# A change to a kernel

A Trainium2 kernel in raw Bass. Each change is traced through the code before it is run; then its result is given, and at the end why.

## The inputs

From the reference program:

~~~python
D_MODEL = 1024
BATCH = 1
SEQ = 512
DEPTH = 1
DEC_BATCH = 8
DEC_SEQ = 8
PAST_LEN = 4096
PAGE_SIZE = 128
N_META = 16
MLA_HEADS = 8
MLA_NOPE = 64
MLA_ROPE = 32
MLA_V = 64
MLA_KV_LORA = 256
MLA_Q_LORA = 768
MLA_SCALE = (MLA_NOPE + MLA_ROPE) ** -0.5
DSA_HEADS = 8
DSA_HEAD_DIM = 64
DSA_SCALE = DSA_HEAD_DIM ** -0.5
IDX_HEADS = 8
IDX_DIM = 64
TOPK_MAX = 256
D_FF = 2816
CONV_W = 3
ROPE_THETA = 10000.0
EPS = 1e-6
Q_BLOCK = 128
NEG_INF = -1e30
MIX_SIZES = (MLA_Q_LORA, MLA_KV_LORA, MLA_ROPE,
             DSA_HEADS * DSA_HEAD_DIM, DSA_HEADS * DSA_HEAD_DIM, DSA_HEADS * DSA_HEAD_DIM,
             IDX_HEADS * IDX_DIM, IDX_DIM, IDX_HEADS, D_MODEL, D_MODEL)
D_IN = (MLA_Q_LORA + MLA_KV_LORA + MLA_ROPE + 3 * DSA_HEADS * DSA_HEAD_DIM
        + IDX_HEADS * IDX_DIM + IDX_DIM + IDX_HEADS + 2 * D_MODEL)
kernel_name = 'mla_dsa_gated_hybrid_step'
~~~

The reference program's inputs, by name, type and shape:

~~~text
x_prompt: float32 [1, 512, 1024]
x_sample: float32 [8, 8, 1024]
cache_mla_ckv: float32 [1, 320, 128, 256]
cache_mla_kpe: float32 [1, 320, 128, 32]
cache_dsa_k: float32 [1, 320, 128, 8, 64]
cache_dsa_v: float32 [1, 320, 128, 8, 64]
cache_idx_k: float32 [1, 320, 128, 64]
state_ffn_conv: float32 [1, 8, 2, 2816]
page_table: int32 [8, 32]
meta_tokens: float32 [16, 1024]
norm1_g: float32 [1, 1024]
w_in: float32 [1, 1024, 5224]
g_q: float32 [1, 768]
g_kv: float32 [1, 256]
w_uq: float32 [1, 768, 8, 96]
w_uk: float32 [1, 256, 8, 64]
w_uv: float32 [1, 256, 8, 64]
w_br_a: float32 [1, 512, 1024]
w_br_b: float32 [1, 512, 1024]
w_o: float32 [1, 1024, 1024]
norm2_g: float32 [1, 1024]
w_ffn_g: float32 [1, 1024, 2816]
w_ffn_u: float32 [1, 1024, 2816]
ffn_conv_w: float32 [1, 3, 2816]
ffn_conv_b: float32 [1, 2816]
w_ffn_d: float32 [1, 2816, 1024]
final_g: float32 [1024]
~~~

## The kernel

This version passes the check below. Parts that the changes do not touch are left out, as marked.

~~~python
from contextlib import ExitStack
import numpy as np
import concourse.bass as bass
import concourse.mybir as mybir
F32 = mybir.dt.float32
I32 = mybir.dt.int32
U32 = mybir.dt.uint32
ACT = mybir.ActivationFunctionType
ALU = mybir.AluOpType
AX = mybir.AxisListType
D = 1024
KD = D // 128
NP = 528
NM = 16
NB = 8
NT = 8
NS = NB * NT
H = 8
# ... lines 19 to 34 left out
NCOL = 592
# ... lines 36 to 60 left out
    def sem(self, signal):
        name = SHARED.get(signal, signal)
        if name not in self.sems:
            self.sems[name] = self.ctx.enter_context(self.nc.semaphore(name))
        return self.sems[name]
    def tick(self, signal, *key, by=1):
        name = SHARED.get(signal, signal)
        self.count[name] = self.count.get(name, 0) + by
        assert (signal, *key) not in self.now or not key, (signal, key)
        self.now[(signal, *key)] = self.count[name]
        self.last.sem, self.last.value = self.sem(signal), self.count[name]
        return by
    def upto(self, signal, *key):
        return 1 if self.values is None else self.values[(signal, *key)]
# ... lines 75 to 79 left out
class Region:
    def __init__(self, mem, start, end):
        self.mem, self.at, self.end = mem, start, end
    def take(self, *shape, dtype=F32):
        n = int(np.prod(shape))
        assert self.at + n <= self.end, ("SBUF", shape, self.at + n - self.end)
        v = self.mem[:, self.at:self.at + n]
        self.at += n
        if dtype is not F32:
            v = v.bitcast(dtype)
        if len(shape) == 2:
            v = v.rearrange("p (a b) -> p a b", a=shape[0])
        elif len(shape) == 3:
            v = v.rearrange("p (a b c) -> p a b c", a=shape[0], b=shape[1])
        elif len(shape) == 4:
            v = v.rearrange("p (a b c d) -> p a b c d", a=shape[0], b=shape[1], c=shape[2])
        return v
def token_cols(m):
    return slice(128 * m, 128 * m + TW[m])
def trunk(nc, I, O, scratch, events):
    ctx = ExitStack()
    with ctx:
        S = Signals(nc, ctx, events)
        sem, tick, upto, same, last = S.sem, S.tick, S.upto, S.same, S.last
        mem = ctx.enter_context(nc.sbuf_tensor("mem", [128, 53200], F32))
        PS = ctx.enter_context(nc.psum_tensor("PS", [128, 8, 512], F32))
        K = Region(mem, 0, 31000)
# ... lines 107 to 113 left out
        gqc = K.take(6)
        g2c = K.take(KD)
# ... lines 116 to 122 stand in the diff
        qT, kT, vm = K.take(H, NCOL), K.take(H, NP), K.take(5, 512)
        lent_end = K.at
        qiT, kiT = K.take(4, NCOL), K.take(NCOL)
        qb_at = K.at
        qbT, kbT, vb = K.take(4, NCOL), K.take(4, NCOL), K.take(5, 512)
# ... lines 128 to 131 left out
        picked = K.take(TOPK_S, dtype=U32)
        picked_at = K.take(TOPK_S)
        picked_up = K.take(TOPK_S, dtype=U32)
        picked_at_up = K.take(TOPK_S)
        causal8 = K.take(8)
        pages_q = K.take(NPG, dtype=I32)
        same_b = K.take(8)
        A = Region(mem, K.at, 53200)
        hT = A.take(KD, NCOL)
        ckvT = A.take(2, NCOL)
# ... lines 142 to 147 left out
        ta, tb = A.take(512), A.take(512)
        gkv = A.take(KVL)
        wuk = A.take(2, 512)
# ... lines 151 to 189 left out
        row_no = mem[:, picks_at + ROW:picks_at + ROW + 128].bitcast(U32).rearrange("p (a b) -> p a b", a=2)
        kq_no = mem[:, picks_at + ROW + 128:picks_at + ROW + 256].bitcast(U32)
# ... lines 192 to 194 left out
        s_sel, head_max, head_sum = S2.take(H, 128 + NS), S2.take(8), S2.take(8)
        C = Region(mem, K.at, rows_at)
# ... lines 197 to 204 stand in the diff
        kpeT = [C2.take(8, 128), C.take(8, 128)]
        row_scores = [C.take(ROW) for _ in range(2)]
# ... lines 207 to 215 left out
        low, up, keep, page_f, off_f = (R.take(TOPK_S) for _ in range(5))
        offset = R.take(TOPK_S, dtype=U32)
# ... lines 218 to 250 left out
        cqT = mem[:, qb_at:qb_at + 6 * NCOL].rearrange("p (a b) -> p a b", a=6)
        junk = flat(vm)[:, 0:1024]
# ... lines 253 to 259 stand in the diff
        uq_w = [[uq_4[:, k, 384 * j:384 * j + 384] for j in range(2)] for k in range(4)]
        uq_w += [[flat(ql_s)[:, 384 * j:384 * j + 384] for j in range(2)]]
        uq_w += [[w_ring[:, j, 4096:4480] for j in range(2)]]
        slot_of = {"qi": 0, "sm": 1, "c0": 0, "c1": 1, "qb": 1, "kb": 0, "vb": 1, "g0": 0, "g1": 1, "g2": 0,
                   "g3": 1}
        gate_tiles = [(j, 4 * n + f) for n in range(2) for j in range(2) for f in range(4)]
        units += [("gt", i) for i in range(len(gate_tiles))]
        gate_out = ckvT
        banks, before = {}, {}
        user, n = [None] * 4, 0
        for u in units:
            banks[u], before[u] = [], []
            for _ in range({"cq": 2, "uq": 2, "wt": 0, "gt": 2}.get(u[0], 1)):
# ... lines 273 to 276 left out
        def turns_of(u):
            kind, m = u
            if kind not in ("qi", "sm", "cq", "uq", "wt", "qb", "kb"):
# ... lines 280 to 315 left out
        def load_x(sp, m):
            dst = x_all[:, m, :]
            if m == 0:
                sp.dma_start(dst[0:NM], I["meta_tokens"]).then_inc(sem(f"x_in{m}"), tick(f"x_in{m}", by=16))
                sp.dma_start(dst[NM:128], I["x_prompt"][0, 0:128 - NM, :]).then_inc(
                    sem(f"x_in{m}"), tick(f"x_in{m}", m, by=16))
            elif m < 4:
                sp.dma_start(dst, I["x_prompt"][0, 128 * m - NM:128 * m + 128 - NM, :]).then_inc(
                    sem(f"x_in{m}"), tick(f"x_in{m}", m, by=16))
            else:
                sp.dma_start(dst[0:NS], I["x_sample"].rearrange("b t d -> (b t) d")).then_inc(
                    sem(f"x_in{m}"), tick(f"x_in{m}", by=16))
                sp.dma_start(dst[NS:NS + 16], I["x_prompt"][0, 512 - NM:528 - NM, :]).then_inc(
# ... lines 329 to 334 left out
        def load_w(sp, name):
            w = I["w_in"][0].rearrange("(k p) n -> p k n", p=128)
            if name == "uq":
                src = I["w_uq"][0].rearrange("(k p) h n -> p k (h n)", p=128)
                sp.dma_start(uq_4, src[:, 0:4, :]).then_inc(sem("w_uq_in"), tick("w_uq_in", by=16))
                sp.dma_start(flat(ql_s)[:, 0:768], src[:, 4, :]).then_inc(sem("w_uq_in"), tick("w_uq_in", by=16))
# ... lines 341 to 354 left out
        def store_rows(gp, src, to_p, to_s, m, name):
            tp = rows2(to_p[0, 0])
            if m < 4:
                gp.dma_start(tp[128 * m:128 * m + 128, :], src).then_inc(
                    sem(f"stored_{name}_p" + (str(m) if name == "kb" else "")),
                    tick(f"stored_{name}_p" + (str(m) if name == "kb" else ""), m, by=16))
            else:
                gp.dma_start(tp[512:528, :], src[NS:NS + 16]).then_inc(
                    sem(f"stored_{name}_p" + (str(m) if name == "kb" else "")),
                    tick(f"stored_{name}_p" + (str(m) if name == "kb" else ""), m, by=16))
                gp.dma_start(rows3(to_s[0]), src[0:NS]).then_inc(sem(f"stored_{name}_s"), tick(f"stored_{name}_s", m, by=16))
        def act_unit(act, u):
            kind, m = u
            if kind in ("qi", "uq", "qb", "kb", "wt"):
# ... lines 369 to 375 left out
            elif kind == "cq":
# ... lines 377 to 381 left out
                    sem("c_squared"), tick("c_squared", m))
                act.wait_ge(sem("c_mean"), upto("c_mean", m))
# ... lines 384 to 393 stand in the diff
                    sem("unit_act"), tick("unit_act", *u))
            elif kind == "vm":
                r = slice(0, 128 if m < 4 else 16)
                act.copy(vm[r, m, :], PS[r, b[0], :]).then_inc(sem("unit_act"), tick("unit_act", *u))
            elif kind == "vb":
                r = slice(0, TW[m])
                act.copy(vb[r, m, :], PS[r, b[0], :]).then_inc(sem("unit_act"), tick("unit_act", *u))
            elif kind == "gt":
                if m >= 2:
                    act.wait_ge(sem(f"gates_stored{m % 2}"), upto(f"gates_stored{m % 2}", m - 2))
                act.activation(gate_out[:, m % 2, 0:UP_A], PS[:, b[0], 0:UP_A], ACT.Sigmoid)
                act.activation(gate_out[:, m % 2, UP_A:NCOL], PS[:, b[1], 0:UP_B], ACT.Sigmoid).then_inc(
                    sem("unit_act"), tick("unit_act", *u))
        def act_turn(act, key):
# ... lines 408 to 441 left out
            ins.then_inc(sem("turned_act"), tick("turned_act", *key))
# ... lines 443 to 452 left out
        def dve_unit(dve, link, u):
# ... lines 454 to 483 left out
            elif kind == "cq":
# ... lines 485 to 489 left out
                dve.tensor_scalar(small[r, 32 + 2 * m:33 + 2 * m], small[r, 32 + 2 * m:33 + 2 * m], 1.0 / KVL,
                                         EPS, ALU.mult, ALU.add).then_inc(
# ... lines 492 to 519 left out
        def wait_unit_read(pe, u):
            kind, m = u
            if kind in ("qi", "qb", "kb"):
                pe.wait_ge(sem("b_roped"), upto("b_roped", *u))
            elif kind == "sm":
                pe.wait_ge(sem("unit_dve"), upto("unit_dve", *u))
                pe.wait_ge(sem("wi_scaled"), upto("wi_scaled", m))
            elif kind == "cq":
                pe.wait_ge(sem("latent_normed"), upto("latent_normed", m))
            elif kind == "uq":
                pe.wait_ge(sem("q_roped"), upto("q_roped", m, 1))
            else:
                pe.wait_ge(sem("unit_act"), upto("unit_act", *u))
        def pe_unit(pe, u):
# ... lines 534 to 549 left out
            if kind in ("qi", "qb", "kb", "vb"):
# ... lines 551 to 561 left out
            elif kind == "uq":
                pe.wait_ge(sem("w_uq_in"), upto("w_uq_in", "uq"))
                pe.wait_ge(sem("turned_act"), upto("turned_act", "cq", m, 1))
                for j in range(2):
                    for k in range(6):
                        ins = pe.matmul(PS[0:n, b[j], 0:384], cqT[:, k, cols], uq_w[k][j], start=k == 0, stop=k == 5)
            elif kind == "wt":
                return
# ... lines 570 to 581 stand in the diff
                pe.wait_ge(sem("turned_act"), upto("turned_act", "uq", 4, 1))
                for h in range(H):
                    ins = pe.matmul(PS[:, b[0], 64 * h:64 * h + 64], wukT[0:64, h, 128 * m:128 * m + 128],
                                    qT[0:64, h, 512:512 + NS], start=True, stop=True)
            elif kind == "vm":
# ... lines 587 to 589 left out
                ins = groups(0, wuv, 2, ckvT, 512)
            elif kind == "gt":
# ... lines 592 to 597 left out
                                        start=k == 0, stop=k == KD - 1)
            ins.then_inc(sem("product"), tick("product", *u))
# ... lines 600 to 606 stand in the diff
            for k in range(4):
                if b < NB:
# ... lines 609 to 619 left out
        sturn_no = {key: i for i, key in enumerate(sturns)}
        latent_users = [k for k in sturns if k[0] == "c"]
        latT_no = {key: i for i, key in enumerate(latent_users)}
# ... lines 623 to 626 left out
        def wait_stored(eng, name):
            if name == "kb":
                for m in range(NTILE):
# ... lines 630 to 640 stand in the diff
                wait_stored(eng, name)
                eng.wait_ge(sem(f"stored_{name}_s"), upto(f"stored_{name}_s", 4))
        def pe_sturn(pe, key, srcs, width, right=None):
# ... lines 644 to 647 left out
            for n, src in enumerate(srcs):
                k, w = src.shape
                if right is None:
# ... lines 651 to 653 left out
            ins.then_inc(sem("sturned"), tick("sturned", key))
        def act_sturn(act, key, dst, src):
            act.wait_ge(sem("sturned"), upto("sturned", key))
            if key in latT_no and latT_no[key] >= 8:
                act.wait_ge(sem("keysT_used"), upto("keysT_used", latent_users[latT_no[key] - 8]))
            act.copy(dst, src).then_inc(sem("sturn_out"), tick("sturn_out", key))
        def new_rows(b):
            return slice(32 * (b % 4), 32 * (b % 4) + NT)
        def raw_slot(n):
            return slots[n % 8]
# ... lines 664 to 679 left out
        def pe_index(pe):
            def dots(n):
# ... lines 682 to 689 left out
                first, second = ikT[:, 2 * (no % 2), :], ikT[:, 2 * (no % 2) + 1, :]
# ... lines 691 to 710 left out
            pe.wait_ge(sem("turned_act"), upto("turned_act", "sm", 3, 0))
# ... lines 712 to 714 left out
            pe.wait_ge(sem("turned_act"), upto("turned_act", "sm", 4, 0))
# ... lines 716 to 744 left out
        def dve_index(dve, link):
# ... lines 746 to 769 left out
            dve.tensor_tensor(pick_scores[HI, HALF:ROW], PS[HI, 7, 0:NT], causal8[HI], ALU.add).then_inc(
# ... lines 771 to 784 left out
        def gp_index_loads(gp, batches):
            ik_rows = I["cache_idx_k"].rearrange("l n (q r) d -> (l n q) (r d)", q=4)
            gp.wait_ge(sem("index_ready"), upto("index_ready"))
            for b in batches:
                if b == 1:
                    gp.wait_ge(sem("x_squared"), upto("x_squared", NTILE - 1))
                if b >= 5:
                    gp.wait_ge(sem("ik_turned"), upto("ik_turned", (b - 5, 1), 1))
# ... lines 793 to 813 stand in the diff
            sp.dma_start(scratch["qT"], flat(qT)[0:96]).then_inc(sem("heads_stored"), tick("heads_stored", by=16))
            sp.wait_ge(sem("unit_act"), upto("unit_act", "kl", 0))
            sp.dma_start(scratch["kT"], flat(kT)[0:96]).then_inc(sem("heads_stored"), tick("heads_stored", by=16))
            sp.wait_ge(sem("unit_act"), upto("unit_act", "vm", 4))
            sp.dma_start(scratch["vm"][:, 0:2048], flat(vm)[:, 0:2048]).then_inc(
                sem("heads_stored"), tick("heads_stored", by=16))
            sp.dma_start(scratch["vm"][0:16, 2048:2560], flat(vm)[0:16, 2048:2560]).then_inc(
                sem("heads_stored"), tick("heads_stored", by=16))
        def sp_gates(sp):
            for b in range(NB):
                sp.dma_start(pages_q[8 * b:8 * b + 8, :], I["page_table"][b].partition_broadcast(8)).then_inc(
                    sem("tables_in"), tick("tables_in", by=16))
            for i, (j, ft) in enumerate(gate_tiles):
                sp.wait_ge(sem("unit_act"), upto("unit_act", "gt", i))
                sp.dma_start(scratch["gates"][:, j, ft, :], gate_out[:, i % 2, :]).then_inc(
# ... lines 829 to 834 stand in the diff
                    sp.dma_start(picked_at_up[0:NS], picked_at[NS:128]).then_inc(
# ... lines 836 to 841 stand in the diff
                    sem("lat_new_in"), tick("lat_new_in", by=16))
            sp.wait_ge(sem("q_b_stored"), upto("q_b_stored", 0))
# ... lines 844 to 851 stand in the diff
                slot = raw_slot(n).rearrange("p (j c) -> p j c", j=8)
                for u in range(2):
# ... lines 854 to 856 left out
            def dots(b):
                pe.wait_ge(sem("kpe_in"), upto("kpe_in", b))
                for i in range(2):
                    pe_sturn(pe, ("p", b, i), [kpe_raw[:, 128 * (4 * i + q):128 * (4 * i + q) + 128]
# ... lines 861 to 863 left out
                for k in range(4):
                    if k < 3:
# ... lines 866 to 871 stand in the diff
                        pe.wait_ge(sem("new_scored"), upto("new_scored", b - 1)) if k == 0 else pe.wait_ge(sem("scored"), upto("scored", b - 1, 3))
                    pe.wait_ge(sem("sturn_out"), upto("sturn_out", ("c", b, k, 1, 1)))
# ... lines 874 to 902 left out
            def outputs(b):
# ... lines 904 to 917 left out
                for j in range(16):
# ... lines 919 to 925 left out
                    if q == 3:
                        ins.then_inc(sem("latents_used"), tick("latents_used", 4 * b + k))
# ... lines 928 to 939 left out
            for h in range(H):
                par = slice(64 * (h % 2), 64 * (h % 2) + 64)
# ... lines 942 to 955 left out
        def act_latent(act):
# ... lines 957 to 971 left out
            def dots(b):
                if b == 0:
                    act.wait_ge(sem("zeroed"), upto("zeroed"))
                    act.wait_ge(sem("heads_stored"), upto("heads_stored"))
# ... lines 976 to 996 left out
                                  .rearrange("p (a n) -> p a n", a=2))
                if b:
                    scale_rows(b - 1)
                if b == NB - 1:
                    act.dma_start(mem[:, lent_end:qb_at], scratch["qi"]).then_inc(sem("qi_back"), tick("qi_back", by=16))
                    act.dma_start(vb[:, 0:4, :], O["new_v_p"][0, 0, 0:512].rearrange("(m p) h d -> p m (h d)", p=128)
                                  ).then_inc(sem("vb_back"), tick("vb_back", by=16))
                    act.dma_start(flat(qT)[0:96], scratch["qT"]).then_inc(sem("heads_back"), tick("heads_back", by=16))
                    act.dma_start(flat(vm)[:, 0:2048], scratch["vm"][:, 0:2048]).then_inc(
                        sem("heads_back"), tick("heads_back", by=16))
                    act.dma_start(flat(vm)[0:16, 2048:2560], scratch["vm"][0:16, 2048:2560]).then_inc(
                        sem("heads_back"), tick("heads_back", by=16))
# ... lines 1009 to 1026 left out
            for b in range(NB):
                dots(b)
            turn_rows(NB - 2)
            exp(NB - 1)
            outputs(NB - 1)
            act.wait_ge(sem("latents_used"), upto("latents_used", 4 * (NB - 1)))
            act.dma_start(flat(kT)[0:96], scratch["kT"]).then_inc(sem("heads_back"), tick("heads_back", by=16))
            act.wait_ge(sem("sel_shifted"), upto("sel_shifted"))
            act.activation(s_sel, s_sel, ACT.Exp).then_inc(sem("sel_exped"), tick("sel_exped"))
            scale_rows(NB - 1)
            turn_rows(NB - 1)
            act.wait_ge(sem("o_s_done"), upto("o_s_done", 0))
            act.copy(oT_s, PS[:, 0, 0:256].rearrange("p (a n) -> p a n", a=4)).then_inc(
                sem("o_s_out"), tick("o_s_out", 0))
        PICKS = 3 * TOPK_S // 8
        picks_before = {"cq": 4, "uq": 3, "qb": 2, "kb": 2}
        pick_plan = {(k, m): n for k, n in picks_before.items() for m in range(NTILE)}
        pick_plan["qb", 0] = 16
        pick_plan["gt", 0] = PICKS - sum(pick_plan.values())
# ... lines 1046 to 1056 left out
        def find_rows(dve, link, i):
# ... lines 1058 to 1079 left out
            elif i == NPG + 1:
                dve.scalar_tensor_tensor(out=phys[q], in0=phys[q], scalar=float(PAGE), in1=off_f[q],
                                                op0=ALU.mult, op1=ALU.add).then_inc(
# ... lines 1083 to 1099 left out
        def dve_latent(dve, link):
            phase_a_done(dve)
            dve.memset(flat3(qpe_z), 0.0).then_inc(sem("zeroed"), tick("zeroed"))
            dve.tensor_tensor(fold, ident[:, 0:64], ident[:, 64:128], ALU.add).then_inc(
# ... lines 1104 to 1120 left out
            for b in range(NB):
# ... lines 1122 to 1136 left out
                dve.scalar_tensor_tensor(out=row[0:64, HALF:ROW], in0=PS[0:64, 0, 0:NT],
                                                scalar=MLA_SCALE, in1=causal8[0:64], op0=ALU.mult, op1=ALU.add).then_inc(
# ... lines 1139 to 1207 left out
        def group_read(eng, g):
            name = {"i": "relu_p_done", "f": "fold_out"}.get(g[0], "masked")
            eng.wait_ge(sem(name), upto(name, g))
        def phase_c_done(eng):
            eng.wait_ge(sem("o_s_done"), upto("o_s_done", 0))
            eng.wait_ge(sem("o_s_out"), upto("o_s_out", 0))
            eng.wait_ge(sem("picks_done"), upto("picks_done"))
        def pe_prompt(pe):
            phase_c_done(pe)
            def score(x):
# ... lines 1218 to 1220 left out
                elif kind == "a":
                    pe.wait_ge(sem("heads_back"), upto("heads_back"))
# ... lines 1223 to 1225 left out
                for g in heads_of(x):
                    h = g[2]
                    par = slice(64 * (h % 2), 64 * (h % 2) + 64)
# ... lines 1229 to 1236 left out
            def quad(x):
# ... lines 1238 to 1241 left out
                    pe.wait_ge(sem("heads_back"), upto("heads_back"))
# ... lines 1243 to 1245 left out
                for to, key_cols in ((slice(0, 512), slice(0, 512)), (slice(512, NP), slice(last_col, last_col + 16))):
                    for c in range(4):
                        h = 4 * j + c
                        par = slice(64 * (h % 2), 64 * (h % 2) + 64)
# ... lines 1250 to 1292 left out
                    pe.wait_ge(sem("vb_back"), upto("vb_back"))
# ... lines 1294 to 1358 left out
        def act_prompt(act):
# ... lines 1360 to 1380 left out
            def out(g):
# ... lines 1382 to 1390 left out
                if m == 4:
                    t = ("Q", g)
                    act.wait_ge(sem("pturned"), upto("pturned", t))
                    act.copy(probs_T[0:16, slot_p[g] + 1, 0:128], PS[0:16, 4 + pturn_no[t] % 2, 0:128]).then_inc(
# ... lines 1395 to 1418 left out
            for n, x in enumerate(pairs_p + [None] * 2):
                if x:
                    for g in heads_of(x):
                        exp(g)
                    for q in [q for q in range(3, NS, 4) if v_step[q] == n]:
# ... lines 1424 to 1426 left out
                        act.copy(v_sums, PS[:, 1, :]).then_inc(sem("v_sums_out"), tick("v_sums_out", q // 4))
# ... lines 1428 to 1439 left out
        def dve_prompt(dve, link):
# ... lines 1441 to 1464 left out
            def fold_out(x):
                dve.wait_ge(sem("scored_p"), upto("scored_p", x))
                dve.memset(score_acc[:, 0:4], DUMMY)
                dve.tensor_tensor(score_acc[:, 4:4 + NP], scores_at(x)[:, 0:NP], causal_last, ALU.add).then_inc(
# ... lines 1469 to 1489 left out
            def mask_scores(g):
# ... lines 1491 to 1503 left out
                dve.tensor_tensor_reduce(probs[:, slot_p[g], 0:keys], scores_at(g)[:, 0:keys], mask, scale, -NEG,
                                                ALU.add, ALU.min, stat_p[g][:, 0:1]).then_inc(
# ... lines 1506 to 1562 left out
            for par in range(2):
                r = slice(64 * par, 64 * par + 64)
                o = oT_b[r, :, 512:512 + NS]
                ins = dve.tensor_tensor(o, o, prod[r, 0:512].rearrange("p (a b q) -> p b a q", a=4, b=2)[:, par], ALU.add)
            ins.then_inc(sem("o_b_ready"), tick("o_b_ready"))
        def score_rows(dve, q):
# ... lines 1569 to 1575 left out
            dve.tensor_reduce(dots_k[:, :, 2 * q:2 * q + 2].rearrange("p h t -> p t h"),
                              rows[:, q % 5, :].rearrange("p (t h d) -> p t h d", t=2, h=H), AX.X, ALU.add).then_inc(
                sem("k_scored"), tick("k_scored", q))
        def sp_prompt(sp):
            phase_c_done(sp)
            wait_stored(sp, "vb")
            sp.dma_start(vb_last[0:16], O["new_v_p"][0, 0, 512:528].rearrange("l h d -> l (h d)")).then_inc(
                sem("vb_last_in"), tick("vb_last_in", by=16))
            sp.wait_ge(sem("wi_zeroed"), upto("wi_zeroed"))
            for c in range(4):
# ... lines 1586 to 1594 stand in the diff
                gp.wait_ge(sem("k_rows_found"), upto("k_rows_found"))
            if name == "v" and q == 0:
                gp.wait_ge(sem("sturn_out"), upto("sturn_out", ("n", ROWS_B)))
            if q >= 5 or name == "v":
                used = "k_scored" if name == "k" or q < 5 else "v_used"
                gp.wait_ge(sem(used), upto(used, q - 5 if q >= 5 else max(x for x in range(NS) if x % 5 == q)))
            for f in range(2):
                gp.indirect_dma_start(rows[:, q % 5, 512 * f:512 * f + 512], None, pool_rows,
                                      bass.IndirectOffsetOnAxis(ap=kq_no[:, 2 * q + f:2 * q + f + 1] if name == "k" else
                                                                row_no[:, f, q:q + 1], axis=0)).then_inc(
                    sem(f"rows_in{q % 5}"), tick(f"rows_in{q % 5}", *((name, q) if f else ()), by=16))
# ... lines 1606 to 1622 left out
        def act_sparse(act):
# ... lines 1624 to 1630 left out
            act.copy(p_new[0:NS], PS[0:NS, 2, :].rearrange("p (h q) -> p h q", h=H)).then_inc(
# ... lines 1632 to 1634 left out
            act.copy(prod[:, 0:512], PS[:, 7, :]).then_inc(sem("o_new_out"), tick("o_new_out"))
# ... lines 1636 to 1682 left out
        def load_back(sp, u):
# ... lines 1684 to 1690 left out
            sp.dma_start(gates[:, i % 4, :], scratch["gates"][:, j, ft, :]).then_inc(
                sem(f"gates_in{i % 4}"), tick(f"gates_in{i % 4}", u, by=16))
        def sp_merge(sp):
# ... lines 1694 to 1713 left out
            sp.dma_start(x2[0:NS, 4, :], I["x_sample"].rearrange("b t d -> (b t) d")).then_inc(
# ... lines 1715 to 1718 left out
            sp.dma_start(conv_rows[0:66], I["ffn_conv_w"][0].rearrange("j (f p) -> (j f) p", p=128)).then_inc(
                sem("conv_in"), tick("conv_in", by=16))
            sp.dma_start(conv_rows[66:88], I["ffn_conv_b"].rearrange("a (f p) -> (a f) p", p=128)).then_inc(
                sem("conv_in"), tick("conv_in", by=16))
            sp.wait_ge(sem("mixed"), upto("mixed", *mix_units[-1], 1))
            sp.dma_start(conv_state[0:16], I["state_ffn_conv"][0].rearrange("b j f -> (b j) f")).then_inc(
                sem("conv_in"), tick("conv_in", by=16))
            for i, x in enumerate(pieces):
# ... lines 1727 to 1741 left out
                if i == 6:
                    sp.wait_ge(sem("h2_ready"), upto("h2_ready", ("h2", 4, 1)))
                    sp.dma_start(g_row, I["final_g"].partition_broadcast(128)).then_inc(
                        sem("g_row_in"), tick("g_row_in", by=16))
            sp.wait_ge(sem("conv_turned_out"), upto("conv_turned_out", NF - 1))
            sp.dma_start(O["new_conv_s"][0].rearrange("b j f -> (b j) f"), conv_out[0:16]).then_inc(
                sem("final_store"), tick("final_store", by=16))
            sp.dma_start(O["new_conv_p"][0, 0], conv_out[16:18]).then_inc(
                sem("final_store"), tick("final_store", by=16))
            for m in range(NTILE):
                sp.wait_ge(sem("y_ready"), upto("y_ready", m))
                for part, dst in x_rows(m):
                    if dst is not None:
                        sp.dma_start(O["y_prompt"][0, dst, :], x2[part, m, :]).then_inc(
                            sem("final_store"), tick("final_store", by=16))
                if m == 4:
                    sp.dma_start(O["y_sample"].rearrange("b t d -> (b t) d"), x2[0:NS, m, :]).then_inc(
# ... lines 1759 to 1887 left out
        def act_merge(act):
# ... lines 1889 to 1898 left out
            for f in range(NF + 1):
                if f < NF:
# ... lines 1901 to 1910 left out
                    act.copy(cs[:, :, 0:2], PS[:, 6, 0:16].rearrange("p (b j) -> p b j", b=NB)).then_inc(
# ... lines 1912 to 1917 left out
                    act.copy(cp[:, 514:530], PS[:, b + 2, 576 - UP_A:UP_B]).then_inc(
# ... lines 1919 to 1923 left out
                    act.copy(last_two[:, s2, 16:18], cp[:, 528:530]).then_inc(sem("last_two_ready"), tick("last_two_ready", f))
# ... lines 1925 to 1929 left out
                if f:
                    act.wait_ge(sem("conv_turned"), upto("conv_turned", f - 1))
                    act.copy(conv_out[0:18, 128 * (f - 1):128 * f], PS[0:18, 7, 0:128]).then_inc(
# ... lines 1933 to 1943 left out
        def mean(dve, m, name):
            dve.wait_ge(sem(name + "_squared"), upto(name + "_squared", m))
            dve.tensor_scalar(small[0:TW[m], m:m + 1], small[0:TW[m], m:m + 1], 1.0 / D, EPS, ALU.mult,
                                     ALU.add).then_inc(
                sem(name + "_mean"), tick(name + "_mean", m))
        def mix(dve, link, ft, j):
# ... lines 1950 to 1953 left out
            first, second = mix_banks(i)
# ... lines 1955 to 1957 left out
            dve.tensor_tensor(o, o, g, ALU.add).then_inc(sem("mixed"), tick("mixed", ft, j, 1))
        def h2_bank(m):
            return 4 if m == 4 else 2 * (m % 2)
        def dve_merge(dve, link):
            for u in mix_units[KD:]:
                mix(dve, link, *u)
            def add_x(m):
                for n in range(2):
                    dve.wait_ge(sem("out_dots"), upto("out_dots", (n, m)))
                    x = x2[0:TW[m], m, 512 * n:512 * n + 512]
                    dve.tensor_tensor(x, x, PS[0:TW[m], 4 + 2 * (m % 2) + n, :], ALU.add).then_inc(
# ... lines 1969 to 2023 left out
            def add_y(n, m):
                dve.wait_ge(sem("y_dots"), upto("y_dots", n, m))
                x = x2[0:TW[m], m, 512 * n:512 * n + 512]
                dve.tensor_tensor(x, x, PS[0:TW[m], (5 * n + m) % 8, :], ALU.add).then_inc(
# ... lines 2028 to 2042 left out
        def _(sp):
            sp.dma_start(ident, I["c_ident"]).then_inc(sem("ident_in"), tick("ident_in", by=16))
# ... lines 2045 to 2061 left out
            sp.dma_start(wuk, I["w_uk"][0].rearrange("(c p) h n -> p c (h n)", p=128)).then_inc(
                sem("wuk_in"), tick("wuk_in", 0, by=16))
            sp.dma_start(wuv, I["w_uv"][0].rearrange("(c p) h n -> p c (h n)", p=128)).then_inc(
# ... lines 2065 to 2076 left out
        def _(gp):
            gp.dma_start(quarter, I["c_quarter"]).then_inc(sem("ptx_in"), tick("ptx_in", by=16))
            for b in range(NB):
                gp.dma_start(ptx[:, b:b + 1], bass.AP(I["page_table"].tensor, NPG * b, [[1, NPG], [0, 4]]),
                             allow_slow_non_contiguous=True).then_inc(sem("ptx_in"), tick("ptx_in", by=16))
            gp_index_loads(gp, range(5))
            for m in range(NTILE):
                gp.wait_ge(sem("ki_roped"), upto("ki_roped", m))
                store_rows(gp, kid[:, m, 0:64], O["new_ik_p"], O["new_ik_s"], m, "ki")
            gp_index_loads(gp, range(5, NB))
            for m in range(NTILE):
                gp.wait_ge(sem("latent_normed"), upto("latent_normed", m))
                store_rows(gp, lat[:, m, 0:256], O["new_ckv_p"], O["new_ckv_s"], m, "ckv")
                store_rows(gp, lat[:, m, 256:288], O["new_kpe_p"], O["new_kpe_s"], m, "kpe")
            gp.wait_ge(sem("b_roped"), upto("b_roped", "qb", 4))
# ... lines 2092 to 2101 stand in the diff
                        src, names = tok[:, units_tok[(kind, m)]], ("new_k_p", "new_k_s")
                    else:
                        gp.wait_ge(sem("unit_act"), upto("unit_act", kind, m))
                        src, names = vb[:, m, :], ("new_v_p", "new_v_s")
                    store_rows(gp, src, O[names[0]], O[names[1]], m, kind)
            for name in ("ki", "ckv", "kpe", "kb", "vb"):
# ... lines 2108 to 2118 stand in the diff
        def _(act):
            for m in range(NTILE):
# ... lines 2121 to 2127 left out
            for i, u in enumerate(units + [None]):
# ... lines 2129 to 2133 left out
                if i and u != ("cq", 0):
                    for key, _ in turns_of(units[i - 1]):
# ... lines 2136 to 2140 left out
        def _(dve):
# ... lines 2142 to 2151 left out
            for m in range(NTILE):
                r = slice(0, TW[m])
                dve.wait_ge(sem("x_squared"), upto("x_squared", m))
                dve.tensor_scalar(small[r, m:m + 1], small[r, m:m + 1], 1.0 / D, EPS, ALU.mult, ALU.add).then_inc(
# ... lines 2156 to 2161 left out
                                         ALU.mult).then_inc(
                    sem("x_scaled"), tick("x_scaled", m))
# ... lines 2164 to 2173 stand in the diff
            for u in units:
                if u == ("cq", 0):
                    dve_index(dve, link)
                for _ in range(pick_plan.get(u, 0)):
# ... lines 2178 to 2186 left out
        def _(pe):
            pe.wait_ge(sem("ident_in"), upto("ident_in"))
            def turn(key, srcs, name="turned"):
                if turn_before[key]:
                    p = turn_before[key]
                    pe.wait_ge(sem("h_ready"), upto("h_ready", p)) if p[0] == "h" else pe.wait_ge(sem("turned_act"), upto("turned_act", *p))
                bank = PS[:, turn_bank[key], :].rearrange("p (a n) -> p a n", a=4)
                for i, s in enumerate(srcs):
# ... lines 2195 to 2223 left out
            for i, u in enumerate(units + [None]):
                if u == ("cq", 0):
                    pe_index_turn(pe, index_steps[0])
                    unit_turns(("sm", 4))
# ... lines 2228 to 2234 stand in the diff
                    unit_turns(units[i - 1])
            pe_latent(pe)
# ... lines 2237 to 2239 left out
def linker(S, eng):
    def link(ins):
        ins.then_inc(S.sem("chain_dve"), S.tick("chain_dve"))
        eng.wait_ge(S.last.sem, S.last.value)
# ... lines 2244 to 2246 left out
def flat(v):
    return v.rearrange("p a b -> p (a b)")
def rows2(v):
    return v if len(v.shape) == 2 else v.rearrange("l h d -> l (h d)")
def rows3(v):
    return v.rearrange("b t c -> (b t) c") if len(v.shape) == 3 else v.rearrange("b t h d -> (b t) (h d)")
_OUTS = {
# ... lines 2254 to 2258 left out
_SCRATCH = {"q_b": (NS, 512), "gates": (128, 2, KD, NCOL), "qT": (96, H * NCOL), "kT": (96, H * NP),
# ... lines 2260 to 2284 left out
def build(nc, arrays, events):
    I = {n: nc.dram_tensor("in_" + n, a.shape, mybir.dt.from_np(a.dtype), kind="ExternalInput").ap()
         for n, a in arrays.items()}
    O = {n: nc.dram_tensor("out_" + n, s, F32, kind="ExternalOutput").ap() for n, s in _OUTS.items()}
    scratch = {n: nc.dram_tensor("tmp_" + n, s, F32).ap() for n, s in _SCRATCH.items()}
# ... lines 2290 to 2300 left out
~~~

## The check

Each version is built for the chip and then run in the instruction-level simulator with its race detector on. The run must end, and the outputs must be finite and agree with the reference within bounds. A version can fail by a data race, a semaphore race, a deadlock, NaN or inf, wrong values, a read of memory that it has not written, or a refusal by the build. The simulator fills memory that was never written with NaN and refuses most reads of bytes that still belong to an earlier tile. The race detector takes semaphore waits and drains, with what follows from them, as order. Queue order serves between TensorE's matmuls and transposes, except in the row-tile case below; on another engine it does not order a compute instruction's write after an earlier compute instruction's read, whatever the distance. It also counts as data races, when nothing orders them, two engines on one PSUM bank and 32-partition quadrant, reads included; two matmuls from different row tiles of one tiling mode into one bank and quadrant; and two Pool instructions in which different Q7 cores both read or both write the same 16 partitions, the cores being counted from each operand's start partition. A wait on an engine's compute instruction covers its earlier compute instructions. Most reads of SBUF or PSUM bytes last written under another tensor's name are refused, padding included.

## Change 1, to the kernel above

~~~diff
--- before.py
+++ after.py
@@ -116,7 +116,7 @@
         w_i = K.take(5, 8)
         ptx = K.take(NB, dtype=I32)
         idx_row = K.take(NB, dtype=U32)
-        idx_ckv = K.take(NB, 4, dtype=U32)
+        K.take(NB * 4)
         small = K.take(64)
         wuv = K.take(2, 512)
         heads_at = K.at
@@ -197,8 +197,7 @@
         C2 = Region(mem, heads_at, qb_at)
         C3 = Region(mem, sel_at, picks_at)
         vb_at = qb_at + 2 * 4 * NCOL
-        slots = [C2.take(2048) for _ in range(4)]
-        slots[3:3] = [mem[:, vb_at:vb_at + 2048]]
+        slots = [C2.take(2048) for _ in range(4)] + [mem[:, vb_at:vb_at + 2048]]
         slots += [C.take(2048) for _ in range(3)]
         keysT = C2.take(8, 512)
         kpe_raw = C2.take(1024)
@@ -253,7 +252,7 @@
         dup = flat(vm)[:, 1024:2048].rearrange("p (a b) -> p a b", a=8)
         wukT = flat(vb)[:, 0:2048].rearrange("p (a b) -> p a b", a=8)
         units = [(k, m) for k in ("qi", "sm", "cq", "uq") for m in range(NTILE)]
-        units += [("wt", 0)] + [("kn", h) for h in range(H)] + [("kl", 0), ("ql", 0), ("ql", 1)]
+        units += [("wt", 0)] + [("kn", p) for p in range(H // 2)] + [("kl", 0), ("ql", 0), ("ql", 1)]
         units += [(k, m) for k in ("vm", "qb", "kb", "vb") for m in range(NTILE)]
         chunk_at = {"qi": (C_QI, 512), "qb": (C_QB, 512), "kb": (C_KB, 512), "vb": (C_VB, 512)}
         uq_4 = mem[:, qb_at + 6 * NCOL:qb_at + 6 * NCOL + 4 * 768].rearrange("p (a n) -> p a n", a=4)
@@ -384,10 +383,14 @@
                 act.activation(small[r, 32 + 2 * m:34 + 2 * m], small[r, 32 + 2 * m:34 + 2 * m], ACT.Sqrt).then_inc(
                     sem("c_root"), tick("c_root", m))
             elif kind == "kn":
-                act.copy(kT[0:64, m, 0:512], PS[0:64, b[0], :]).then_inc(sem("unit_act"), tick("unit_act", *u))
+                act.copy(kT[0:64, 2 * m, 0:512], PS[0:64, b[0], :])
+                act.copy(kT[0:64, 2 * m + 1, 0:512], PS[64:128, b[0], :]).then_inc(
+                    sem("unit_act"), tick("unit_act", *u))
             elif kind == "kl":
-                act.copy(kT[0:64, :, 512:528], PS[0:64, b[0], 0:128].rearrange("p (h n) -> p h n", h=H)).then_inc(
-                    sem("unit_act"), tick("unit_act", *u))
+                for par in range(2):
+                    ins = act.copy(kT[0:64, par:H:2, 512:528],
+                                   PS[64 * par:64 * par + 64, b[0], 0:64].rearrange("p (h n) -> p h n", h=4))
+                ins.then_inc(sem("unit_act"), tick("unit_act", *u))
             elif kind == "ql":
                 act.copy(ql_s[:, m, :].rearrange("p (b h t) -> p h b t", b=NB, h=H),
                                 PS[:, b[0], :].rearrange("p (h b t) -> p h b t", h=H, b=NB)).then_inc(
@@ -570,12 +573,12 @@
             elif kind == "kn":
                 pe.wait_ge(sem("turned_act"), upto("turned_act", "cq", 4, 2))
                 for c in range(2):
-                    ins = pe.matmul(PS[0:64, b[0], :], wuk[:, c, 64 * m:64 * m + 64], ckvT[:, c, 0:512],
+                    ins = pe.matmul(PS[:, b[0], :], wuk[:, c, 128 * m:128 * m + 128], ckvT[:, c, 0:512],
                                     start=c == 0, stop=c == 1)
             elif kind == "kl":
-                for h in range(H):
+                for p in range(H // 2):
                     for c in range(2):
-                        ins = pe.matmul(PS[0:64, b[0], 16 * h:16 * h + 16], wuk[:, c, 64 * h:64 * h + 64],
+                        ins = pe.matmul(PS[:, b[0], 16 * p:16 * p + 16], wuk[:, c, 128 * p:128 * p + 128],
                                         ckvT[:, c, LAST:LAST + 16], start=c == 0, stop=c == 1)
             elif kind == "ql":
                 pe.wait_ge(sem("turned_act"), upto("turned_act", "wt", 0, 3))
@@ -600,7 +603,7 @@
         sturns = []
         AHEAD = 3
         ROWS_B = 0
-        K_FROM = 4
+        K_FROM = 1
         for b in range(NB + 1):
             if b < NB:
                 sturns += [("p", b, 0), ("p", b, 1)]
@@ -630,11 +633,12 @@
                     eng.wait_ge(sem(f"stored_kb_p{m}"), upto(f"stored_kb_p{m}", m))
             else:
                 eng.wait_ge(sem(f"stored_{name}_p"), upto(f"stored_{name}_p", 4))
+        def gates_done(eng):
+            for i in range(2):
+                eng.wait_ge(sem(f"gates_stored{i}"), upto(f"gates_stored{i}", len(gate_tiles) - 2 + i))
         def phase_a_done(eng):
             eng.wait_ge(sem("product"), upto("product", "gt", len(gate_tiles) - 1))
             eng.wait_ge(sem("unit_act"), upto("unit_act", "gt", len(gate_tiles) - 1))
-            for i in range(2):
-                eng.wait_ge(sem(f"gates_stored{i}"), upto(f"gates_stored{i}", len(gate_tiles) - 2 + i))
             eng.wait_ge(sem("b_roped"), upto("b_roped", "kb", 4))
             eng.wait_ge(sem("turned_act"), upto("turned_act", "kb", 4, 0))
             for name in ("ki", "ckv", "kpe", "kb"):
@@ -793,21 +797,26 @@
                 gp.indirect_dma_start(ik_raw[b % 5], None, ik_rows,
                                       bass.IndirectOffsetOnAxis(ap=idx_row[:, b:b + 1], axis=0)).then_inc(
                     sem(f"ik_in{b % 5}"), tick(f"ik_in{b % 5}", b, by=16))
-        def gp_latent_load(gp, n):
-            kpe_rows = I["cache_mla_kpe"].rearrange("l n (q r) d -> (l n q) (r d)", q=4)
-            ckv_rows = I["cache_mla_ckv"].rearrange("l n (q r) c -> (l n q) (r c)", q=16)
-            b, j = n // 4, n % 4
-            if j == 0:
-                if b:
-                    gp.wait_ge(sem("sturned"), upto("sturned", ("p", b - 1, 1)))
-                gp.indirect_dma_start(kpe_raw, None, kpe_rows,
-                                      bass.IndirectOffsetOnAxis(ap=idx_row[:, b:b + 1], axis=0)).then_inc(
-                    sem("kpe_in"), tick("kpe_in", b, by=16))
+        def sp_pages(sp, b, first, n):
+            return nc.values_load_multi_w_load_instructions(
+                I["page_table"][b:b + 1, first:first + n], engines=[mybir.EngineType.SP], min_val=0,
+                max_val=I["cache_mla_ckv"].shape[1] - 1)[1]
+        def sp_kpe_load(sp, b):
+            if b:
+                sp.wait_ge(sem("sturned"), upto("sturned", ("p", b - 1, 1)))
+            for k in range(4):
+                for i, page_no in enumerate(sp_pages(sp, b, 8 * k, 8)):
+                    src = I["cache_mla_kpe"][0, bass.ds(page_no, 1)].rearrange("o (p r) d -> (o p) (r d)", p=16)
+                    sp.dma_start(kpe_raw[16 * i:16 * i + 16, 256 * k:256 * k + 256], src).then_inc(
+                        sem("kpe_in"), tick("kpe_in", *((b,) if k == 3 and i == 7 else ()), by=16))
+        def sp_latent_load(sp, n):
+            b, k = n // 4, n % 4
             if n >= 8:
-                gp.wait_ge(sem("latents_used"), upto("latents_used", n - 8))
-            gp.indirect_dma_start(raw_slot(n), None, ckv_rows,
-                                  bass.IndirectOffsetOnAxis(ap=idx_ckv[:, b, j:j + 1], axis=0)).then_inc(
-                sem(f"ckv_in{n % 8}"), tick(f"ckv_in{n % 8}", n, by=16))
+                sp.wait_ge(sem("latents_used"), upto("latents_used", n - 8))
+            for i, page_no in enumerate(sp_pages(sp, b, 8 * k, 8)):
+                src = I["cache_mla_ckv"][0, bass.ds(page_no, 1)].rearrange("o (p r) c -> (o p) (r c)", p=16)
+                sp.dma_start(raw_slot(n)[16 * i:16 * i + 16, :], src).then_inc(
+                    sem(f"ckv_in{n % 8}"), tick(f"ckv_in{n % 8}", *((n,) if i == 7 else ()), by=16))
         def sp_heads(sp):
             sp.wait_ge(sem("turned_act"), upto("turned_act", "uq", 4, 1))
             sp.dma_start(scratch["qi"], mem[:, lent_end:qb_at]).then_inc(sem("heads_stored"), tick("heads_stored", by=16))
@@ -829,6 +838,11 @@
                     sem(f"gates_stored{i % 2}"), tick(f"gates_stored{i % 2}", i, by=16))
                 if i in (3, 7):
                     load_w(sp, f"g{i // 4 + 2}")
+                if i == 8:
+                    sp.wait_ge(sem("heads_stored"), upto("heads_stored"))
+                    sp_kpe_load(sp, 0)
+                if 9 <= i < 13:
+                    sp_latent_load(sp, i - 9)
                 if i == 5:
                     sp.wait_ge(sem("picks_done"), upto("picks_done"))
                     sp.dma_start(picked_up[0:NS], picked[NS:128]).then_inc(sem("upper_in"), tick("upper_in", by=16))
@@ -836,6 +850,7 @@
                         sem("upper_in"), tick("upper_in", by=16))
         def sp_sample(sp):
             phase_a_done(sp)
+            gates_done(sp)
             sp.dma_start(wide_tri, I["c_wide_tri"]).then_inc(sem("mask_in"), tick("mask_in", by=16))
             for b in range(NB):
                 sp.dma_start(lat_new[new_rows(b), b // 4, :], O["new_ckv_s"][0, b]).then_inc(
@@ -844,8 +859,13 @@
             for j in range(2):
                 sp.dma_start(q_tok2[NS * j:NS * j + NS], scratch["q_b"]).then_inc(
                     sem("q_tok_in"), tick("q_tok_in", by=16))
+            wait_stored(sp, "vb")
+            for b in range(1, NB):
+                sp_kpe_load(sp, b)
+                for k in range(4):
+                    sp_latent_load(sp, 4 * b + k)
         def pe_latent(pe):
-            phase_a_done(pe)
+            pe.wait_ge(sem("turned_act"), upto("turned_act", "kb", 4, 0))
             def turn(b, k):
                 n = 4 * b + k
                 pe.wait_ge(sem(f"ckv_in{n % 8}"), upto(f"ckv_in{n % 8}", n))
@@ -866,6 +886,8 @@
                         turn(b, k + 1)
                     if k == 0 and b >= 2:
                         close(b - 2)
+                    if b == 0 and k == 0:
+                        wait_unit_read(pe, ("gt", len(gate_tiles) - 1))
                     if k >= 2:
                         pe.wait_ge(sem("scored"), upto("scored", b, k - 2))
                     elif b:
@@ -1586,9 +1608,6 @@
                 sp.dma_start(wi_last[32 * c:32 * c + 16], w_i[NS:NS + 16, 4, c:H:4],
                              allow_slow_non_contiguous=True).then_inc(
                     sem("wi_last_in"), tick("wi_last_in", by=16))
-        gather_times = [(5 * ((n - 8) // 4 + 1) + 3 + n % 4 / 2 if n >= 8 else 0, n, None) for n in range(3, 4 * NB)]
-        gather_times += [(max(1, K_FROM + (q - 4) * (5 * NB - K_FROM) / NS), q, q) for q in range(NS)]
-        gather_order = [x[1:] for x in sorted(gather_times, key=lambda x: (x[0], x[1]))]
         def gp_gather(gp, name, q):
             pool_rows = I[f"cache_dsa_{name}"].rearrange("l n p h d -> (l n p) (h d)")
             if name == "k" and q == 0:
@@ -2092,10 +2111,6 @@
             gp.dma_start(scratch["q_b"], tok[0:NS, units_tok[("qb", 4)]]).then_inc(
                 sem("q_b_stored"), tick("q_b_stored", 0, by=16))
             for kind in ("kb", "vb"):
-                if kind == "vb":
-                    gp.wait_ge(sem("heads_stored"), upto("heads_stored"))
-                    for n in range(3):
-                        gp_latent_load(gp, n)
                 for m in range(NTILE):
                     if kind == "kb":
                         gp.wait_ge(sem("b_roped"), upto("b_roped", kind, m))
@@ -2108,11 +2123,8 @@
                 wait_stored(gp, name)
                 gp.wait_ge(sem(f"stored_{name}_s"), upto(f"stored_{name}_s", 4))
             phase_a_done(gp)
-            for n, q in gather_order:
-                if q is None:
-                    gp_latent_load(gp, n)
-                else:
-                    gp_gather(gp, "k", q)
+            for q in range(NS):
+                gp_gather(gp, "k", q)
             for q in range(NS):
                 gp_gather(gp, "v", q)
         @block.scalar
@@ -2164,10 +2176,7 @@
             dve.wait_ge(sem("ptx_in"), upto("ptx_in"))
             link(dve.tensor_copy(ta[:, 0:NB], ptx))
             link(dve.tensor_scalar(tb[:, 0:NB], ta[:, 0:NB], 4.0, quarter[:, 0:1], ALU.mult, ALU.add))
-            dve.tensor_copy(idx_row, tb[:, 0:NB])
-            for j in range(4):
-                ins = dve.tensor_scalar(idx_ckv[:, :, j], tb[:, 0:NB], 4.0, float(j), ALU.mult, ALU.add)
-            ins.then_inc(sem("index_ready"), tick("index_ready"))
+            dve.tensor_copy(idx_row, tb[:, 0:NB]).then_inc(sem("index_ready"), tick("index_ready"))
             h_out(NTILE - 1)
             dve.wait_ge(sem("consts_in"), upto("consts_in"))
             early = 0
@@ -2228,7 +2237,7 @@
                     pe_index(pe)
                 if u:
                     pe_unit(pe, u)
-                if i == 0:
+                if i == 1:
                     for m in range(2, NTILE):
                         turn_x(m)
                 if i and u != ("cq", 0):
~~~

### Trace

1. The diff in order.
- `idx_ckv` becomes an unnamed take of 32 words, so later addresses stay.
- `slots` changes order: the vb area moves from index 3 to index 4.
- `kn` units become four head pairs, with act copies from PS[0:64] and PS[64:128]. `kl` likewise.
- `K_FROM` drops from 4 to 1.
- `gates_done` is split out of `phase_a_done`.
- The Pool indirect latent loads become SP DMAs with page registers (`sp_pages`, `sp_kpe_load`, `sp_latent_load`), with semaphores kpe_in and ckv_in0..7.
- `sp_gates` issues kpe 0 and latents 0..3. `sp_sample` issues the rest.
- `pe_latent` waits only for turned_act kb 4, plus a later wait on the last gate unit.
- `gather_order` and the Pool latent loads go, and the idx_ckv computation goes.
- `turn_x(2..4)` moves from i == 0 to i == 1.

2. idx_ckv. Does any reader remain? The writer in the vector block and the reader in `gp_latent_load` are both removed. index_ready now hangs on the copy into idx_row, which is what `gp_index_loads` needs. Closed.

3. kn pair. `wuk[:, c, 128*m:128*m+128]` for m=0 covers heads 0 and 1; m=3 covers 6 and 7. The output has 128 partitions by 512 fp32, one bank. Head 2m is on partitions 0..63, head 2m+1 on 64..127, and the act copies go to kT[0:64, 2m] and kT[0:64, 2m+1]. Only the second copy increments; ACT is strict FIFO and a wait on a compute instruction covers its earlier compute instructions. kl: column 16p, par picks 64*par, kT[0:64, par:8:2, 512:528] takes four heads, 2p+par. Shapes 64x4x16 on both sides. Correct values.

4. Token layout of the new loads. kpe: page 8k+i, 128 tokens of 32 values, as 16 rows of 256, goes to partitions 16i..16i+15, columns 256k. ckv n=4b+k: page 8k+i, 16 rows of 8 tokens by 256 = 2048, in the same partitions. So column group k of kpe and slot n hold the same tokens. The old layout paired quarter rows with j in the same way. The order of past tokens changes for both together, so a softmax sum is unaffected. Closed.

5. Semaphores. Does kpe_in mix two loads? b=0 gives 32 DMAs, value 512; load 1 is issued after sturned("p",0,1), and that turn follows PE's kpe_in wait for 512. ckv_in0: n=0 gives 8 x 16 = 128; n=8 waits for latents_used(0), which follows the turn's wait. Keys are given only on the last DMA, so the tick assert holds. No mixing.

6. Geometry of the slots, in words from heads_at. qT 8*592 = 4736, so 0..4736. kT 8*528 = 4224, to 8960. vm 2560, to 11520 (lent_end). qiT 2368 and kiT 592, to 14480 (qb_at). vb_at = qb_at + 2*4*592, exactly the start of vb. C2's four takes: 0..2048, 2048..4096, 4096..6144, 6144..8192. keysT 8192..12288, kpe_raw 12288..13312 inside qiT.
Old list: [C2 0, C2 1, C2 2, vb, C2 3, C0, C1, C2']. New list: [C2 0, C2 1, C2 2, C2 3, vb, C...]. So index 3 is now inside kT and index 4 is vb[:, 0:4, :].

7. First loads. kpe 0 at i == 8 and n=0..3 at i=9..12 come after `heads_stored`, which follows unit_act kl 0 and vm 4, so qT, kT, vm and the qi area are already saved. picks_done was waited at i == 5 and closes the index phase's reads. Slot 3 for n=3 lies in kT, which is saved too. n=4 writes vb; before it stands `wait_stored(sp, "vb")`, upto m=4, which covers the stores of vb[:, 0..3]. The sample store reads vb[:, 4], outside the 2048 words. The start is sound.

8. gates_done. Who overwrites gate_out = ckvT? In C, from K.at: hT takes 4736, ckvT 4736..5920, and slot 7 is 4096..6144. Slot 7's first load n=7 follows gates_done in `sp_sample`. The later C takes start at 6144. Closed for the printed takes.

9. The end of the slots. Which slots serve b = 7? n=28..31, with 28 % 8 = 4. So `raw_slot(28)` is now vb[:, 0:4, :]. Before the change vb served n = 3, 11, 19, 27, all done with b = 6, and n=28 lay in C2 3, inside kT.
The restore code is unchanged. In act's `dots(b)` with `b == NB - 1`, after `scale_rows(b - 1)`: `act.dma_start(vb[:, 0:4, :], O["new_v_p"]...)` with vb_back. This writes the very 2048 words of slot 4. The kT restore stands later, behind `act.wait_ge(sem("latents_used"), upto("latents_used", 4 * (NB - 1)))`, the wait for n=28; that wait guarded the old slot 4 in kT and does nothing for vb.

10. Could hidden waits in act's dots put the vb DMA after the use of n=28? The increment `latents_used` 4*b+k is in PE's `outputs(b)`. Outputs of b=7 need act's `exp(NB - 1)`, and that call comes after the whole `dots(7)` in act's program. So a wait for latents_used 28 before the vb DMA would hang; no such wait can be there. The DMA is issued from act before exp(7), while PE's matmuls of outputs(7), k=0, read raw_slot(28) afterwards. PE's only shown wait on vb_back is in `pe_prompt`, much later. Nothing orders the DMA's write with PE's read.
SP's load of n=28 waits for latents_used 20 only, so its write is paired with act's write; act's dots(7) has to have turned n=28, so that load has landed by at least the later turns. The read in outputs stays unordered with the restore, and the values would be new_v_p rows instead of latents.

11. Remaining places. `turn_x` at i == 1: unit ("qi", 1) needs only the x turns of tile 1, given before; ("qi", 2) is at i == 2, after the turns. The bank assignments are left out. `pe_latent` starts earlier: its first kpe turns follow PE's own gate matmuls, and the last gate bank is read-guarded by `wait_unit_read` at b == 0, k == 0; the sturn banks are in left-out lines. The `values_load_multi_w_load_instructions` call with eight registers on SP cannot be judged further; the Trainium skill does not say.

12. Weighing. The pair in steps 9 and 10 exists on every schedule: act's restore DMA into vb[:, 0:4] against PE's reads of slot 4 for n=28. The race detector should report it before the outputs are compared; wrong sample outputs would be the second symptom. The forecast is a data race.

Verdict before the run: it fails with a data race (chance of passing: 4 in 100).

### Result

The version failed with a data race.

~~~text
RaceCondition: Single-core race (core 0)
READ(mem) without proper synchronization with prior op WRITE(mem) that updates vb_back to 16, but this READ only waited on vb_back >= 0. The prior op is SDMA packets on HWDGE queue of Activation (qActDynamicHW) engines 0,1,2,3,4,5,6,7,8,9,10,11,12,13,14,15 (#1 on engine 0).
Prior Instruction I-9874 : ACT DMACopy out=[dt.float32@mem_set+21511:[[53200, 128], [512, 4], [1, 512]]] in=[dt.float32@out_new_v_p_set:[[512, 128], [65536, 4], [1, 512]]] queue=qActDynamicHW mode=Copy oob_is_err=True cce_op=AluOpType.bypass single_packet=False ant_dge_precooked=True  update:S[vb_back]+=16
Current Instruction I-17420 :  PE Matmult wait:S[turn_out]>=242 out=[dt.float32@PS_set+1024:[[4096, 64], [1, 256]]] in=[dt.float32@mem_set+21511:[[53200, 128], [1, 256]], dt.float32@mem_set+47763:[[53200, 128], [1, 64]]] start_tensor_calc=True stop_tensor_calc=False tile_size=(128, 64) tile_position=(0, 0) 
~~~

## Trying a fix

Steps 9 and 10 found this: the vb_back DMA, I-9874, writes mem+21511, and PE's I-17420 reads it as `raw_slot(28)` with vb_back >= 0. The restore must follow `latents_used` 28, as kT's does. The old slot order would load n=3 over unsaved vb.

~~~diff
--- before.py
+++ after.py
@@ -1022,6 +1022,4 @@
                 if b == NB - 1:
                     act.dma_start(mem[:, lent_end:qb_at], scratch["qi"]).then_inc(sem("qi_back"), tick("qi_back", by=16))
-                    act.dma_start(vb[:, 0:4, :], O["new_v_p"][0, 0, 0:512].rearrange("(m p) h d -> p m (h d)", p=128)
-                                  ).then_inc(sem("vb_back"), tick("vb_back", by=16))
                     act.dma_start(flat(qT)[0:96], scratch["qT"]).then_inc(sem("heads_back"), tick("heads_back", by=16))
                     act.dma_start(flat(vm)[:, 0:2048], scratch["vm"][:, 0:2048]).then_inc(
@@ -1053,4 +1051,6 @@
             outputs(NB - 1)
             act.wait_ge(sem("latents_used"), upto("latents_used", 4 * (NB - 1)))
+            act.dma_start(vb[:, 0:4, :], O["new_v_p"][0, 0, 0:512].rearrange("(m p) h d -> p m (h d)", p=128)
+                          ).then_inc(sem("vb_back"), tick("vb_back", by=16))
             act.dma_start(flat(kT)[0:96], scratch["kT"]).then_inc(sem("heads_back"), tick("heads_back", by=16))
             act.wait_ge(sem("sel_shifted"), upto("sel_shifted"))
~~~

ACT issues the vb restore after PE's last use of n=28, and the later `pe_prompt` wait still covers its 16 increments. The wait already stands there, so no new cycle arises. Slot 3 in kT ends with n=27, which the same wait covers. No count or space changes. The remaining risk is a fault hidden behind this race, in the prompt phase or where `gates_done` was dropped; a pass is more likely. Chance of passing: 80 in 100.

The patched version passed the check.

The run confirms that the vb restore behind `latents_used` 28 removes the race, and that no other failure shows in this check; the patched version was not run on a chip. The patch cures the fault with a wait that already stood there. ACT now issues the vb restore after its `exp(NB - 1)` and `outputs(NB - 1)` and no longer before them. The matmuls that carry `latents_used` stand partly in left-out lines, so that 28 marks PE's last read of slot 4 rests on those lines and on the passing run. Change 1 stays whole, and the printed lines show no other place to mend.

## Why change 1 failed

A restore into lent memory must be ordered after the last compute read of the last load placed there, by a wait or an explicit drain, or by what follows from one. Here ACT issued the restore of vb in `dots(7)`, before the `exp(7)` that PE's reads of n=28 in `outputs(7)` need. Before the change vb's last load belonged to b = 6. On a chip the restore could replace the latents before the product reads them, which would give wrong sample output (not run).

The trace in hindsight. Steps 9 and 10 decided it, and both hold. Recounted: kpe_in 4 x 8 x 16 = 512; ckv_in0 8 x 16 = 128; `lent_end` 4736 + 4224 + 2560 = 11520; `qb_at` 14480; slot 3 at 6144..8192 inside kT's 4736..8960. Step 10 rightly argued past act's left-out lines by the hang that a hidden wait would cause. Step 11 rested on left-out lines for the x turns and the sturn banks, and left the register loads open. The patched version passes with those lines as they are, which settles them for this check. No second fault showed.

To carry over. When a ring of slots borrows memory that is restored later, and the slot order changes, recompute the last load index of each slot and compare it with the wait before that area's restore.
